# A change to a kernel

A Trainium2 kernel in raw Bass. Each change is traced through the code before it is run; then its result is given, and at the end why.

## The inputs

From the reference program:

~~~python
D_MODEL = 1024
BATCH = 1
SEQ = 512
DEPTH = 2
GRID_W = 64
CTX_LEN = 256
D_FF = 4 * D_MODEL
N_MOD = 6
MLA_HEADS = 8
QK_NOPE = 64
QK_ROPE = 32
QK_DIM = QK_NOPE + QK_ROPE
V_DIM = 64
MLA_WIDTH = MLA_HEADS * V_DIM
Q_LORA = 256
KV_LORA = 128
AXIS_DIM = QK_ROPE // 2
ROPE_THETA = 10000.0
Q_BLOCK = 128
SM_SCALE = 1.0 / math.sqrt(QK_DIM)
CONF_WIDTH = 256
CONF_K = 31
SC_WIDTH = 256
SC_K = 3
MIX_WIDTH = MLA_WIDTH + CONF_WIDTH + SC_WIDTH
Q_END = Q_LORA
KV_START = Q_END
KV_END = KV_START + KV_LORA
ROPE_END = KV_END + QK_ROPE
CONF_END = ROPE_END + 2 * CONF_WIDTH
IN_WIDTH = CONF_END + 3 * SC_WIDTH
EPS = 1e-6
DEPTH_2 = 1
HEAD_DIM = 64
ROPE_DIMS = HEAD_DIM // 4
ROPE_THETA_2 = 500000.0
NORM_EPS = 1e-6
NEG_INF = -1e30
NSA_HEADS = 8
NSA_KV_GROUPS = 2
NSA_Q_PER_KV = NSA_HEADS // NSA_KV_GROUPS
CMP_BLOCK = 32
CMP_STRIDE = 16
CMP_HIDDEN = 256
SLC_BLOCK = 64
SLC_TOPN = 16
FORCE_SCORE = 1e3
WIN = 512
NSA_QBLOCK = 64
DIL_PATTERNS = ((128, 1), (512, 4), (2048, 16))
def setup_inputs(seed=0):
    out = dict(first_inputs(seed))
    for name, value in second_inputs(seed + 1).items():
        if name != "x":
            out[name + "_2"] = value
    return out
def setup_inputs(seed=0):
    import zlib
    import numpy as np
    out = dict(_drawn_inputs(seed))
    spreads = {}
    factors = {'g_q': 4.124,
     'conf_dw_b': 3.534,
     'conf_ln_b': 4.733,
     'norm1_g_2': 4.546,
     'nsa_q_norm_2': 8.0,
     'nsa_k_norm_2': 8.0,
     'cmp_pe_k_2': 6.522,
     'dil_q_norm_2': 8.0,
     'dil_k_norm_2': 8.0,
     'cmp_pe_v_2': 6.922,
     'norm2_g_2': 8.0}
    for name, (base, spread) in spreads.items():
        noise = np.random.default_rng([zlib.crc32(name.encode()), seed]).standard_normal(out[name].shape)
        drawn = base * np.exp(spread * noise) if base else spread * noise
        out[name] = __import__('jax').numpy.asarray(drawn.astype(out[name].dtype))
    for name, factor in factors.items():
        out[name] = (out[name] * factor).astype(out[name].dtype)
    return out
~~~

## The kernel

This version passes the check below. Parts that the changes do not touch are left out, as marked.

~~~python
from contextlib import ExitStack
import numpy as np
import concourse.bass as bass
from concourse import mybir
ALU = mybir.AluOpType
ACT = mybir.ActivationFunctionType
AX = mybir.AxisListType
F32 = mybir.dt.float32
FR = mybir.dt.float32r
U32 = mybir.dt.uint32
EPS = 1e-6
NEG = -1e30
LAT = (0, 512)
MOMENTS = (0, 192, 512)
# ... lines 15 to 20 stand in the diff
C_N1, C_N2, C_QN, C_KN, C_DQ, C_DK = 0, 8, 16, 17, 20, 23
UW = 16 + 512 + 16 + 256 + 16
Z_KINDS = ["kv", "kr", "q0", "q1", "g0", "a0", "g1", "a1", "h0", "c0", "h1", "c1", "b0", "b1"]
Z2_KINDS = ["kvc0", "kvc1", "q0", "q1", "q2", "q3", "ks", "kw"]
NAT = [slice(128 * i, 128 * i + 128) for i in range(4)]
STRIDED = [slice(a, 512, 4) for a in range(4)]
PART_OF = {event: part for part, events in {
    "att_products": ("k_mm", "q_mm", "v_mm", "rot", "scores", "turned", "values", "pair", "turned_sums", "center"),
    "sparse_products": ("hid_mm", "hidt_mm", "kz_mm", "vcm_mm", "gate_mm", "bones", "rot2", "bs_mm", "bt_mm", "ns_mm", "nt_mm", "no_mm"),
# ... lines 30 to 36 stand in the diff
    "sparse_evicted": ("bs_exp", "ptc", "ns_exp", "ns_turned", "yn"),
    "dilated_evicted": ("mg", "ds_exp", "ds_turned", "yd"),
    "route_evicted": ("qp", "keys", "g_exp", "chosen", "g"),
    "mix_evicted": ("z_act", "m_hi", "y", "relu", "act_hi", "down0"),
    "peer_evicted": ("gelu", "w_hi", "pd0"),
# ... lines 42 to 48 stand in the diff
    "head_rows": ("rope_scaled", "rope_sin", "rope_cos", "rope_add", "blocks"),
    "sparse_rows": ("bs_masked", "bs_max", "bs_less", "bs_sum", "bs_recip", "bs_gate", "bs_gated", "bs_ready",
# ... lines 51 to 57 left out
class Signal:
    def __init__(self, sem, step):
        self.sem, self.step, self.value, self.at = sem, step, 0, {}
# ... lines 61 to 63 left out
class Engine:
    def __init__(self, k, e):
        self.k, self.e, self.seen, self.recent, self.split_to = k, e, {}, None, -1
    def wait_ge(self, name, key):
        if self.k.counting:
            return
        part = PART_OF.get(name, name)
        s = self.k.signals[part]
        value = s.at[name, key]
        if self.seen.get(part, 0) < value:
            self.seen[part] = value
            self.e.wait_ge(s.sem, value)
    def done(self, name, key, step=1):
        part = PART_OF.get(name, name)
        s = self.k.signals.get(part)
        if s is None:
            s = self.k.signals[part] = Signal(self.k.nc.alloc_semaphore(f"s_{part}"), step)
        s.value += step
        assert self.k.counting or s.at[name, key] == s.value, (name, key)
        s.at[name, key] = s.value
        if step == 1:
            self.recent = (name, key)
        return s.sem, step
# ... lines 87 to 94 left out
class Ring:
    def __init__(self, bufs):
        self.bufs, self.at = bufs, {}
        self.begin()
    def begin(self):
        self.free, self.held = [(i, ()) for i in range(len(self.bufs))], {}
    def take(self, eng, key, *ends):
        i, before = self.free.pop(0)
        for end in before:
            eng.wait_ge(*end)
        self.at[key] = self.bufs[i]
        if ends:
            self.free.append((i, ends))
        else:
            self.held[key] = i
        return self.bufs[i]
    def give(self, key, *ends):
        self.free.append((self.held.pop(key), ends))
    def of(self, key):
        return self.at.get(key, self.bufs[0])
class Linear:
    def __init__(self, name, nslab, K, ncol, segs, hh, hl, ready, ends, side=1, order=None):
        self.name, self.nslab, self.K, self.ncol, self.hh, self.hl = name, nslab, K, ncol, hh, hl
        self.segs = segs if callable(segs) else lambda c: segs
        self.ready, self.ends, self.side, self.order = ready, ends, side, order or list(range(K))
# ... lines 120 to 132 left out
class Room:
    def __init__(self, nc, at):
        self.nc, self.at = nc, at
    def tensor(self, name, shape, dt=F32):
# ... lines 137 to 139 left out
        t = self.nc.alloc_sbuf_tensor_at(name, shape, dt, offset=self.at)
        self.at += (size + 31) // 32 * 32
        return t
def memory(k, nc, io):
    base = Room(nc, (nc.sbuf_base + 63) // 64 * 64)
    new = base.tensor
# ... lines 146 to 151 stand in the diff
    k.WKV = nc.alloc_sbuf_tensor_at("WKV", [128, 1024], F32, offset=base.at)
    k.td = [new(f"TD{i}", [128, 768]) for i in range(2)]
    k.rs = [new(f"RS{i}", [128, 768]) for i in range(2)]
    k.epsc = new("epsc", [128, 1])
    k.ident = new("ident", [128, 128])
    k.ones = new("ones", [128, 128])
# ... lines 158 to 162 left out
    k.cols = [new(f"cols{i}", [128, 165]) for i in range(2)]
    k.MODs = [new(f"MODs{i}", [128, 48, 2]) for i in range(2)]
    k.mrow = [new(f"mrow{i}", [128, 256]) for i in range(2)]
    k.csil = new("csil", [128, 48])
    k.AB = new("AB", [128, 6, 8, 2])
# ... lines 168 to 176 left out
    k.U = new("U", [128, 2, UW])
    k.CH = new("CH", [128, 2, UW])
    k.g2 = [new(f"G2{i}", [128, 768]) for i in range(2)]
    k.AHm = nc.alloc_sbuf_tensor_at("AHm", [128, 4, 768], FR, offset=r.at)
    k.ALm = nc.alloc_sbuf_tensor_at("ALm", [128, 4, 768], FR, offset=r.at + 12288)
# ... lines 182 to 189 stand in the diff
    k.V = new("V", [128, 6, 512])
    k.qr = [new(f"QR{i}", [96, 768]) for i in range(2)]
# ... lines 192 to 280 left out
def plan_slabs(k, io):
    plan = []
    mods = [[("mod", l, s) for s in range(25)] for l in range(2)]
    k.mods = {}
    def put(name, i, src):
        plan.append((name, i, True, src))
    def mod(m):
        if m[2] < 24:
            plan.append((m[0:2], m[2], False, io["w_mod"][m[1], m[2]]))
    def woven(name, n, src, rest, each):
        for i in range(n):
            put(name, i, src(i))
            now = [rest.pop(0) for _ in range(min(each(i), len(rest)))]
# ... lines 294 to 301 stand in the diff
        woven(("w_o", l), 4, lambda s: io["w_o"][l, s], rest, lambda s: 1)
        rest = mods[1] if l == 0 else []
        for g in range(8):
            woven(("up", l, g), 2, lambda s: io["w1"][l, 2 * g + s], rest, lambda s: min(g, 1))
            woven(("down", l, g), 2, lambda s: io["w2"][l, 2 * g + s], rest, lambda s: min(g, 1))
    def plain(name, n, src):
# ... lines 308 to 331 left out
    k.slab_of = {(name, i): n for n, (name, i, _, _) in enumerate(plan)}
    k.split_at = [n for n, p in enumerate(plan) if p[2]]
    k.ordinal = {n: i for i, n in enumerate(k.split_at)}
    k.slab_end = {}
def both(l):
    return [LAT, CTX] if l == 0 else [LAT]
def which(s0):
    return 0 if s0 < 512 else 1
def landed_slab(n):
# ... lines 341 to 371 stand in the diff
    if n >= len(k.plan) or not k.plan[n][2] or n <= act.split_to or n in quarters_of(k):
        return
# ... lines 374 to 381 stand in the diff
        return
# ... lines 383 to 399 stand in the diff
        p = k.psum.take(pe, ("mod", l, s))
        w = place_of(k, n)[:, :].rearrange("p (k n) -> p k n", k=8)
        pe.wait_ge("csil", 0)
        pe.wait_ge(*landed_slab(n))
        for kk in range(8):
            q = 32 * (kk % 4)
            mm = pe.e.matmul(p[q:q + 32, 0:256], k.csil[:, 2 * kk:2 * kk + 32], w[:, kk, :], start=(kk < 4), stop=(kk >= 4),
                             tile_position=(0, q))
        mm.then_inc(*pe.done("mod_mm", (l, s)))
    for q in mod_closes(l, s):
        tensor_mod_close(k, pe, l, q)
def tensor_mod_close(k, pe, l, s):
# ... lines 412 to 418 stand in the diff
    if s == 24:
        return
# ... lines 421 to 432 stand in the diff
        vector_mod_close(k, dve, l, q)
def vector_mod_close(k, dve, l, s):
    p, o = k.psum.of(("mod", l, s)), B_MOD + 2 * s
    dve.wait_ge("mod_col", (l, s))
    m = k.MODs[l][:, 2 * s:2 * s + 2, :]
    dve.e.tensor_reduce(m, p[:, 512:768].rearrange("p (c g r) -> p c r g", c=2, g=4)[:, :, 0:2, :], AX.X,
                        ALU.add).then_inc(*dve.done("mod_sum", (l, s)))
    dve.wait_ge("mod_sum", (l, s))
    dve.e.tensor_tensor(
        m, m, k.cols[l][:, o:o + 2].rearrange("p (c v) -> p c v", v=1).broadcast_to([128, 2, 2]),
        ALU.add).then_inc(*dve.done("mod_set", (l, s)))
def vector_scales(k, dve, l, dst, m, g, plus):
    dve.wait_ge("mod_set", (l, 4 * m + 3))
    for v in range(2):
        dve.e.scalar_tensor_tensor(k.AB[:, dst, :, v], k.MODs[l][:, 8 * m:8 * m + 8, v], plus, k.cols[l][:, g:g + 8],
                                   ALU.add, ALU.mult).then_inc(*dve.done("scale", (l, dst, v)))
def vector_scale_squares(k, dve, l, d):
# ... lines 450 to 456 stand in the diff
        out = {}
# ... lines 458 to 464 stand in the diff
                n = k.slab_of[L.name, c // L.per]
                wh, wl = split_views(k, n, L.K)
                if c not in out:
                    out[c] = ring.take(pe, (L.name, c), *L.ends(c))
                if n not in quarters_of(k):
                    pe.wait_ge("slab_lo", n)
                k.slab_end[n] = (L.name, c)
                cs = slice(128 * (c % L.per), 128 * (c % L.per) + 128)
                for kk in part:
                    first, last = kk == L.order[0], kk == L.order[-1]
                    if n in quarters_of(k):
                        q = 4 * kk // L.K
                        pe.wait_ge("slab_lo", (n, q) if q < 3 else n)
                    pe.wait_ge(*L.ready(kk))
                    for (s0, sn) in L.segs(c):
                        o, z = out[c][:, s0:s0 + sn], slice(s0, s0 + sn)
                        pe.e.matmul(o, wh[:, kk, cs], L.hh[:, kk, z], start=first, stop=False)
                        pe.e.matmul(o, wh[:, kk, cs], L.hl[:, kk, z], start=False, stop=False)
                        mm = pe.e.matmul(o, wl[:, kk, cs], L.hh[:, kk, z], start=False, stop=last)
                if kk == L.order[-1]:
                    mm.then_inc(*pe.done("chunk", (L.name, c)))
        for c in g:
            yield c
        while mods:
            tensor_mod(k, pe, *mods.pop(0)[1:])
def scalar_linear(k, act, L):
    for begun, g in L.groups():
        mods = [m for s in begun for m in k.mods[L.name, s]] + (mods if not begun else [])
        for s in begun:
            scalar_split(k, act, k.slab_of[L.name, s])
# ... lines 495 to 502 left out
def vector_linear(k, dve, L):
    for begun, g in L.groups():
        mods = [m for s in begun for m in k.mods[L.name, s]] + (mods if not begun else [])
# ... lines 506 to 515 left out
def scalar_square(k, act, name, c, src, a, b, squares=None):
    t = (squares or k.TA).take(act, (name, c), ("stat", (name, c)))
    act.e.activation(t[:, a:b], src[:, a:b], ACT.Square).then_inc(*act.done("square", (name, c)))
def scalar_square_summed(k, act, name, c, src, a, b):
    t = k.TA.take(act, (name, c), ("sq_sum", (name, c + 1)) if c < 6 else ("stat", (name, c)))
    act.e.activation(t[:, a:b], src[:, a:b], ACT.Square).then_inc(*act.done("square", (name, c)))
def vector_square_sum(k, dve, name, c, a, b):
    t, before = k.TA.of((name, c)), k.TA.of((name, c - 1))
    dve.wait_ge("square", (name, c))
    if c > 1:
        dve.wait_ge("sq_sum", (name, c - 1))
    dve.e.tensor_tensor(t[:, a:b], t[:, a:b], before[:, a:b], ALU.add).then_inc(*dve.done("sq_sum", (name, c)))
def tensor_stat_sum(k, pe, name, segs, ring=None):
    ring = ring or k.psum
    p = ring.take(pe, ("stat", name), ("rstd_ln", name))
    for c in (6, 7):
        t = k.TA.of((name, c))
        pe.wait_ge(*(("sq_sum", (name, 6)) if c == 6 else ("square", (name, 7))))
        for (s0, sn) in segs:
            mm = pe.e.matmul(p[:, s0:s0 + sn], k.ones[:, :], t[:, s0:s0 + sn], start=(c == 6), stop=(c == 7))
        mm.then_inc(*pe.done("stat", (name, c)))
def tensor_stat(k, pe, name, c, n, segs, ring=None, squares=None, keep=False):
    ring, squares = ring or k.psum, squares or k.TA
    if c == 0:
        ring.take(pe, ("stat", name))
    p, t = ring.of(("stat", name)), squares.of((name, c))
    pe.wait_ge("square", (name, c))
    for (s0, sn) in segs:
        mm = pe.e.matmul(p[:, s0:s0 + sn], k.ones[:, :], t[:, s0:s0 + sn], start=(c == 0), stop=(c == n - 1))
    mm.then_inc(*pe.done("stat", (name, c)))
    if c == n - 1 and not keep:
        ring.give(("stat", name), ("rstd_ln", name))
def scalar_rstd(k, act, name, n, D, segs, ring, *ends):
    scalar_rstd_log(k, act, name, n, D, segs, ring, *ends)
    scalar_rstd_root(k, act, name, segs)
def scalar_rstd_log(k, act, name, n, D, segs, ring, *ends):
    a, b = span(segs)
    p = ring.of(("stat", name))
    r = k.RS.take(act, name, *ends)
    act.wait_ge("stat", (name, n - 1))
    act.e.activation(r[:, a:b], p[:, a:b], ACT.Ln, bias=k.epsc[:, 0:1], scale=1.0 / D).then_inc(*act.done("rstd_ln", name))
def scalar_rstd_root(k, act, name, segs):
    a, b = span(segs)
# ... lines 559 to 566 stand in the diff
            act.wait_ge("norm_t", (name, c, s0))
            for end in free:
                act.wait_ge(*end)
            if shift:
                act.e.activation(hh[:, c, z], t[:, z], ACT.Identity, bias=shift(c, s0)).then_inc(
# ... lines 572 to 578 stand in the diff
            z = slice(s0, s0 + sn)
            b = shift(c, s0) if shift else 0.0
            dve.wait_ge("norm_hi", (name, c, s0))
            for end in free:
                dve.wait_ge(*end)
            i = dve.e.scalar_tensor_tensor(hl[:, c, z], t[:, z], b, hh[:, c, z].bitcast(F32), ALU.add, ALU.subtract)
# ... lines 585 to 597 stand in the diff
    return "norm_t", (name, n - 1, segs[-1][0])
def scalar_y_squares(k, act, y, d, c, segs):
    a, b = span(segs)
    act.wait_ge("scale", (y[1], d, 1))
    over = ("sq_sum", (y, c + 1)) if c < 6 and d == 1 else ("moments", (y, c))
    t = k.TA.take(act, ("yy", y, c), over)
    act.e.activation(t[:, a:b], k.Y[:, c, a:b], ACT.Square).then_inc(*act.done("square", ("yy", y, c)))
    if c < 7 and d == 1:
        t = k.RS.take(act, ("gy", y, c), over)
        for (s0, sn) in segs:
            z, v = slice(s0, s0 + sn), which(s0)
            i = act.e.activation(t[:, z], k.Y[:, c, z], ACT.Square, scale=k.AB[:, d, c, v:v + 1])
        i.then_inc(*act.done("square", ("gy", y, c)))
def vector_xy(k, dve, y, d, c, segs):
    dve.wait_ge("scale", (y[1], d, 1))
    t = k.TD.take(dve, ("xy", y, c), ("sq_sum", (y, c + 1)) if c < 6 else ("moments", (y, c)))
    for (s0, sn) in segs:
# ... lines 615 to 619 left out
    i.then_inc(*dve.done("xy", (y, c)))
def vector_sums(k, dve, y, c, a, b, all_three):
    sums = (("xy", k.TD), ("yy", k.TA), ("gy", k.RS))
    dve.wait_ge("xy", (y, c))
    if all_three:
        dve.wait_ge("square", ("yy", y, c))
        dve.wait_ge("square", ("gy", y, c))
    if c > 1:
        dve.wait_ge("sq_sum", (y, c - 1))
    for kind, ring in sums if all_three else sums[0:1]:
        t, before = ring.of((kind, y, c)), ring.of((kind, y, c - 1))
        i = dve.e.tensor_tensor(t[:, a:b], t[:, a:b], before[:, a:b], ALU.add)
    i.then_inc(*dve.done("sq_sum", (y, c)))
def tensor_moments(k, pe, y, d, l, segs):
    p = k.psum.take(pe, ("moments", y), ("summed", y))
    pe.wait_ge("scale_sq", (l, d))
    for c in (6, 7):
        if c == 6:
            pe.wait_ge("sq_sum", (y, 6))
        for m, o in enumerate(MOMENTS):
            if c == 7:
                pe.wait_ge(*(("xy", (y, 7)) if m == 2 else ("square", ("yy", y, 7))))
            src = k.TD.of(("xy", y, c)) if m == 2 else k.RS.of(("gy", y, 6)) if m == 1 and c == 6 else k.TA.of(("yy", y, c))
            for (s0, sn) in segs:
                v, n, z = which(s0), sn // 4, o + s0 // 4
                w = k.AB[:, (4 + d // 2, d)[m - 1], 7, v:v + 1].broadcast_to([128, 32]) if c == 7 and m > 0 else k.ones[:, 0:32]
                for q in range(4):
                    mm = pe.e.matmul(p[32 * q:32 * q + 32, z:z + n], w, src[:, s0 + n * q:s0 + n * q + n],
                                     start=(c == 6 and m != 1 and s0 == 0), stop=(c == 7 and m > 0 and s0 == segs[-1][0]),
                                     tile_position=(0, 32 * q))
        mm.then_inc(*pe.done("moments", (y, c)))
def tensor_moment(k, pe, y, l, c, segs):
    p = k.psum.of(("moments", y))
    pe.wait_ge("scale_sq", (l, 3))
    pe.wait_ge("square", ("yy", y, c))
    for m, o in enumerate(MOMENTS if c > 5 else MOMENTS[0:2]):
        if m == 2:
            pe.wait_ge(*(("sq_sum", (y, 6)) if c == 6 else ("xy", (y, 7))))
        src = (k.TD.of(("xy", y, c)) if m == 2 else k.TA.of(("yy", y, c)))
        for (s0, sn) in segs:
# ... lines 660 to 667 left out
def tensor_rows(k, pe, names, i, segs):
    p, t = k.psum.take(pe, ("rows", names[i]), ("rstd", names[i])), k.TA.of(("roots", names[0]))
    pe.wait_ge(("inverse1", "inverse2")[i], names[0])
    n, o = sum(sn for _, sn in segs) // 4, 192 * (1 - i)
    for q in range(4):
        mm = pe.e.matmul(p[:, 256 * q:256 * q + n], k.ident[:, 32 * q:32 * q + 1].broadcast_to([128, 128]), t[:, o:o + n],
                         start=True, stop=True)
    mm.then_inc(*pe.done("rows_mm", names[i]))
def scalar_roots(k, act, names, segs, slab, ss):
# ... lines 677 to 684 left out
    act.e.activation(t[:, 576:576 + n], ss[:, 0:n], ACT.Sqrt, bias=k.epsc[:, 0:1],
                     scale=1.0 / 1024).then_inc(*act.done("root2", y))
    for name in names:
        r = k.RS.take(act, name, norm_end(name, 8, segs))
        act.wait_ge("rows_mm", name)
        rows = k.psum.of(("rows", name))[:, :].rearrange("p (q n) -> p q n", q=4)
        for (s0, sn) in segs:
            i = act.e.activation(r[:, s0:s0 + sn].rearrange("p (q n) -> p q n", q=4), rows[:, :, s0 // 4:(s0 + sn) // 4], ACT.Copy)
        i.then_inc(*act.done("rstd", name))
def vector_roots(k, dve, names, segs, xx, ss):
# ... lines 695 to 704 left out
    dve.e.scalar_tensor_tensor(u, p[:, MOMENTS[2]:MOMENTS[2] + n], 2.0, u, ALU.mult, ALU.add).then_inc(*dve.done("gains", (y, 1)))
# ... lines 706 to 708 left out
    dve.e.tensor_tensor(ss[:, 0:n], u, xx[:, 0:n], ALU.add).then_inc(*dve.done("summed", y))
    dve.wait_ge("root2", y)
    dve.e.reciprocal(t[:, 0:n], t[:, 576:576 + n]).then_inc(*dve.done("inverse2", y))
def vector_add_norm_split(k, dve, names, slab, segs, gain, scale, shift, hh, hl, *free):
# ... lines 713 to 715 left out
    def low(c):
        u = k.TD.of((x, c))
        for (s0, sn) in segs:
            z = slice(s0, s0 + sn)
            dve.wait_ge("norm_hi", (x, c, s0))
            for end in free:
                dve.wait_ge(*end)
            i = dve.e.scalar_tensor_tensor(hl[:, c, z], u[:, z], shift(c, s0) if shift else 0.0, hh[:, c, z].bitcast(F32),
                                           ALU.add, ALU.subtract)
        i.then_inc(*dve.done("norm_lo", (x, c)))
    def scaled(c):
        t = k.TD.take(dve, (y, c), ("x_new", (y, c)))
        dve.wait_ge("rstd", y)
        for (s0, sn) in segs:
# ... lines 730 to 732 left out
    def added(c):
        dve.wait_ge("norm_t", (y, c, segs[-1][0]))
        dve.e.tensor_tensor(k.X[:, c, a:b], k.X[:, c, a:b], k.TD.of((y, c))[:, a:b], ALU.add).then_inc(
# ... lines 736 to 739 left out
    for c in range(8):
        u = k.TD.take(dve, (x, c), ("norm_lo", (x, c)))
        dve.wait_ge("rstd", x)
        dve.wait_ge("x_new", (y, c))
        for (s0, sn) in segs:
            z = slice(s0, s0 + sn)
            dve.e.scalar_tensor_tensor(u[:, z], k.X[:, c, z], scale(c, s0), rx[:, z], ALU.mult, ALU.mult).then_inc(
# ... lines 747 to 752 left out
def vector_norm_in_place(k, dve, name, src, segs, gain, key):
    a, b = span(segs)
    r = k.RS.of(name)
    dve.wait_ge("rstd", name)
# ... lines 757 to 759 left out
def sync_start(k, sp, io):
    sp.e.dma_start(k.X[:, :, 0:512], io["xT"]).then_inc(*sp.landed("x_lat"))
    sp.e.dma_start(k.X[:, :, 512:768], io["ctxT"]).then_inc(*sp.landed("x_ctx"))
def pool_start(k, pool, io):
    pool.e.dma_start(k.ident[:, :], io["ident"]).then_inc(*pool.landed("ident"))
    pool.e.dma_start(k.ones[:, :], io["ones"]).then_inc(*pool.landed("ones"))
    for i in range(2):
        pool.e.dma_start(k.cols[i][:, :], io["cols"][i]).then_inc(*pool.landed(f"cols{i}"))
# ... lines 768 to 772 left out
def vector_start(k, dve):
    dve.e.memset(k.epsc[:, :], EPS).then_inc(*dve.done("eps", 0))
    dve.e.memset(k.csil[:, :], 0.0).then_inc(*dve.done("csil_zeroed", 0))
    dve.wait_ge("eps", 0)
    for name in ("cols0", "cols1", "cols2", "cosM", "sinM", "x_lat", "x_ctx"):
        dve.wait_ge(name, 0)
    dve.wait_ge("ident", 0)
    dve.e.tensor_tensor(k.fold[:, :], k.ident[:, 0:64], k.ident[:, 64:128], ALU.add).then_inc(*dve.done("fold", 0))
# ... lines 781 to 788 stand in the diff
    act.wait_ge("cols1", 0)
# ... lines 790 to 823 stand in the diff
    return lambda c, s0: k.MODs[l][:, 8 * m + c, which(s0):which(s0) + 1]
def padded(buf, c, s0, sn):
# ... lines 826 to 829 left out
def z_linear(k, l):
    return Linear(("w_in", l), 7, 8, 256, lambda c: [LAT, CTX] if c < 2 else both(l), k.HH, k.HL,
# ... lines 832 to 838 stand in the diff
                tensor_stat(k, pe, ("qn", l), j, 2, segs, None, k.ZS)
        if c == 7:
# ... lines 841 to 843 left out
            pe.e.matmul(p[0:96, 0:512], k.rotM[:, :], k.KR[:, 0:512], start=True, stop=True).then_inc(*pe.done("rot", (l, "k")))
def scalar_z(k, act, l):
# ... lines 846 to 853 stand in the diff
        kind, p = Z_KINDS[c], k.psum.of((L.name, c))
        if kind[0] in "ac":
# ... lines 856 to 858 left out
        act.wait_ge("chunk", (L.name, c))
# ... lines 860 to 880 left out
        if kind == "g1":
            rows = [(("kvn", l), 128, [LAT, CTX], ("kv_normed", l)), (("qn", l), 256, both(l), ("q_normed", l))]
            for name, D, segs, end in rows:
                scalar_rstd_log(k, act, name, 1 if D == 128 else 2, D, segs, k.psum, end)
            for name, D, segs, end in rows:
                scalar_rstd_root(k, act, name, segs)
def vector_z(k, dve, l):
    if l == 1:
# ... lines 889 to 900 stand in the diff
    L = z_linear(k, l)
    for c in vector_linear(k, dve, L):
# ... lines 903 to 909 left out
        dve.wait_ge("chunk", (L.name, c))
        dve.wait_ge("z_act", (l, Z_KINDS[c - 1]))
        dve.wait_ge("zeroed", (l, 1))
        for (s0, sn) in L.segs(c):
# ... lines 914 to 942 left out
    scored, turned, outs, pairs, head, done = [], [], [], [], [], 0
# ... lines 944 to 997 left out
def tensor_att(k, pe, l):
    segs = both(l)
    if l == 0:
        tensor_mod_close(k, pe, 0, 21)
    for kind, u in att_order(l):
# ... lines 1003 to 1027 left out
        elif kind == "values":
# ... lines 1029 to 1034 left out
            for b in range(nb):
                for half in range(2):
                    t = nb * half + b
                    mm = pe.e.matmul(o[64 * half:64 * half + 64, q0:q0 + 128], k.V[:, k0 // 128 + t, 64 * h:64 * h + 64],
                                     ptb[:, 128 * t:128 * t + 128], start=(b == 0), stop=(b == nb - 1),
                                     tile_position=(0, 64 * half))
# ... lines 1041 to 1043 left out
        elif kind == "pair":
# ... lines 1045 to 1047 left out
            for (s0, sn) in segs:
                for half in range(2):
                    mm = pe.e.matmul(p[64 * half:64 * half + 64, s0:s0 + sn], k.fold[:, :],
                                     k.OT.of((l, 2 * u + half))[:, s0:s0 + sn], start=True, stop=True,
                                     tile_position=(0, 64 * half))
# ... lines 1053 to 1055 left out
            for q in range(nq):
                for half in range(2):
                    n = nq * (2 * u + half) + q
                    mm = pe.e.matmul(p[64 * half:64 * half + 64, 128 * q:128 * q + 128],
                                     k.MX[:, 1, n:n + 1].broadcast_to([128, 64]), k.ident[:, :], start=True, stop=True,
                                     tile_position=(0, 64 * half))
# ... lines 1062 to 1082 left out
    segs = both(l)
# ... lines 1084 to 1087 left out
        for (s0, sn) in (LAT, CTX):
# ... lines 1089 to 1094 left out
        for (s0, sn) in segs:
# ... lines 1096 to 1104 left out
def scalar_att(k, act, l):
    segs = both(l)
    a, b = span(segs)
    act.wait_ge(*z_linear(k, l).end)
    for kind, u in att_order(l):
# ... lines 1110 to 1112 left out
        elif kind == "head":
            h, part = u
# ... lines 1115 to 1121 left out
            elif part == 1:
                qb = k.QR.take(act, (l, h), end)
                act.wait_ge("q_mm", (l, h))
                act.e.activation(qb[:, a:b], k.psum.of(("qh", l, h))[0:96, a:b], ACT.Copy,
                                 scale=SM).then_inc(*act.done("q_head", (l, h)))
# ... lines 1127 to 1168 left out
    segs = both(l)
# ... lines 1170 to 1272 left out
    return k.slab_of[name, max(i for n, i in k.slab_of if n == name)] + 2
def tensor_mix(k, pe, l):
    segs = both(l)
# ... lines 1276 to 1294 left out
    segs = both(l)
# ... lines 1296 to 1298 left out
        for (s0, sn) in segs:
# ... lines 1300 to 1305 left out
    L = o_linear(k, l)
# ... lines 1307 to 1324 left out
        U = up_linear(k, l, g)
# ... lines 1326 to 1351 left out
    segs = both(l)
# ... lines 1353 to 1356 left out
        dve.e.tensor_copy(k.ACC[:, 0:192], k.td[1][:, 256:448]).then_inc(*dve.done("xx_kept", 1))
    for c in range(4, 8):
        for (s0, sn) in segs:
# ... lines 1360 to 1369 left out
    L = o_linear(k, l)
# ... lines 1371 to 1382 left out
        U = up_linear(k, l, g)
# ... lines 1384 to 1508 left out
        for kk in range(8):
# ... lines 1510 to 1539 left out
    L = z2_linear(k)
# ... lines 1541 to 1551 left out
        p, rows = k.psn.take(pe, "gates", ("gate", 0)), k.GIT
# ... lines 1553 to 1558 left out
    L = z2_linear(k)
# ... lines 1560 to 1599 left out
    L = z2_linear(k)
# ... lines 1601 to 1649 left out
    elif i in (5, 6):
# ... lines 1651 to 1672 left out
    elif i in (4, 5, 6):
# ... lines 1674 to 1689 left out
    elif i in (5, 6):
# ... lines 1691 to 1745 left out
        L = dqk_linear(k, hp)
# ... lines 1747 to 1963 left out
    L = mg_linear(k)
# ... lines 1965 to 2131 left out
    def low(c):
        dve.wait_ge("um_hi", c)
        dve.e.scalar_tensor_tensor(k.HL2[:, c, :], k.UP[:, c, :], 0.5, k.HH2[:, c, :].bitcast(F32), ALU.mult,
                                   ALU.subtract).then_inc(*dve.done("um_lo", c))
# ... lines 2136 to 2168 left out
    L = q_linear(k)
# ... lines 2170 to 2402 left out
def sync_early(k, sp, io):
    route = route_order()
    base = k.slab_of[("u", 0), 0]
# ... lines 2406 to 2461 left out
        L = p_linear(k, g)
# ... lines 2463 to 2475 left out
        L = p_linear(k, g)
# ... lines 2477 to 2515 left out
def sync_late(k, sp, io):
    for n in range(k.slab_of[("u", NPRE - 1), 0] + 5, len(k.plan)):
        sync_send(k, sp, n)
    for c in range(8):
        if c >= 4:
            sp.wait_ge(f"out{c % 4}", c - 4)
        sp.wait_ge("x_out", c)
        sp.e.dma_start(io["out"][:, c, :], k.X[:, c, 0:512]).then_inc(*sp.landed(f"out{c % 4}", c))
    for c in range(4, 8):
        sp.wait_ge(f"out{c % 4}", c)
# ... lines 2526 to 2564 left out
def pool_program(k, pool, io):
# ... lines 2566 to 2572 left out
    pool_queries(k, pool, io)
    pool_early(k, pool, io)
# ... lines 2575 to 2581 stand in the diff
    sync_early(k, sp, io)
    sync_late(k, sp, io)
def rings(k):
    k.rings = []
    def ring(bufs):
        k.rings.append(Ring(bufs))
        return k.rings[-1]
    k.psum = ring(k.ps)
    k.psw, k.psn = ring(k.ps[0:2]), ring([p[:, z:z + 512] for p in k.ps[2:4] for z in (0, 512)])
    k.TA, k.TD, k.RS = ring(k.ta), ring(k.td), ring(k.rs)
# ... lines 2592 to 2599 left out
def build(nc, io):
# ... lines 2601 to 2605 left out
    for k.counting in (True, False):
        for ring in k.rings:
# ... lines 2608 to 2611 left out
        pe, act, dve, pool, sp = engines = [Engine(k, e) for e in queues]
# ... lines 2613 to 2674 left out
def lay_out(a):
# ... lines 2676 to 2682 left out
    cols = []
# ... lines 2684 to 2686 left out
        cols.append(np.concatenate([columns(a[n][l]) for n in ("g_pre_mix", "g_post_mix", "g_pre_mlp", "g_post_mlp", "g_q", "g_kv",
                                                              "conf_dw_b", "conf_ln_g", "conf_ln_b", "g_branch")]
                                   + [cw, sw, columns(a["b_mod"][l])], 1))
# ... lines 2690 to 2699 left out
    order = (ch(256) + list(range(320, 416)) + list(range(320, 352)) + ch(0) + ch(128)
# ... lines 2701 to 2710 left out
    order = half(512) + half(640) + half(576) + half(704)
# ... lines 2712 to 2767 left out
~~~

## The check

Each version is built for the chip and then run in the instruction-level simulator with its race detector on. The run must end, and the outputs must be finite and agree with the reference within bounds. A version can fail by a data race, a semaphore race, a deadlock, NaN or inf, wrong values, a read of memory that it has not written, or a refusal by the build. The simulator fills memory that was never written with NaN and refuses most reads of bytes that still belong to an earlier tile. The race detector takes semaphore waits and drains, with what follows from them, as order. Queue order serves between TensorE's matmuls and transposes, except in the row-tile case below; on another engine it does not order a compute instruction's write after an earlier compute instruction's read, whatever the distance. It also counts as data races, when nothing orders them, two engines on one PSUM bank and 32-partition quadrant, reads included; two matmuls from different row tiles of one tiling mode into one bank and quadrant; and two Pool instructions in which different Q7 cores both read or both write the same 16 partitions, the cores being counted from each operand's start partition. A wait on an engine's compute instruction covers its earlier compute instructions. Most reads of SBUF or PSUM bytes last written under another tensor's name are refused, padding included.

## Change 1, to the kernel above

~~~diff
--- before.py
+++ after.py
@@ -15,6 +15,7 @@
 CTX = (512, 256)
 SLAB = 2048
 NPRE = 22
+FIRST = (0, 4, 1, 5, 2, 6, 3, 7)
 SM = 1.0 / float(np.sqrt(np.float64(96)))
 G_PRE, G_POST, G_PRE2, G_POST2, G_Q, G_KV, DW_B, LN_G, LN_B, G_BR, CW, SW, B_MOD = (
     0, 8, 16, 24, 32, 34, 35, 37, 39, 41, 49, 111, 117)
@@ -30,7 +31,7 @@
     "dilated_products": ("ds_mm", "dt_mm", "do_mm"),
     "route_products": ("keys_mm", "chosen_mm", "g_mm"),
     "mod_products": ("mod_mm", "mod_col"),
-    "rms_rows": ("square", "rstd_ln", "xx", "rstd", "root1", "root2"),
+    "rms_rows": ("square", "rstd_ln", "xx", "roots", "rstd", "root1", "root2"),
     "sums": ("moments", "rows_mm"),
     "att_evicted": ("k_head", "q_head", "v", "p_exp", "p_turned", "o_out", "sum_rows", "silu"),
     "heads_evicted": ("kvc", "rope_raw", "rope_sq", "rope_ln", "rope_rstd", "vsw", "gate_rows", "gate", "dv", "hid_rows", "hid", "kz", "vcm"),
@@ -42,7 +43,7 @@
     "merge_evicted": ("y_hi", "um_hi"),
     "zeros": ("eps", "csil_zeroed", "fold", "zeroed", "kv_zeroed", "pc_zeroed", "kd_zeroed"),
     "scaled": ("scale", "scale_sq", "gains", "cols_scaled", "mod_sum", "mod_set"),
-    "normed": ("norm_t", "norm_lo", "x_new", "sq_sum", "xy", "inverse1", "inverse2", "summed", "xx_kept", "kv_normed", "q_normed", "branch"),
+    "normed": ("x_sq", "norm_t", "norm_lo", "x_new", "sq_sum", "xy", "inverse1", "inverse2", "summed", "xx_kept", "kv_normed", "q_normed", "branch"),
     "convolved": ("tap", "conv", "centered", "conf_normed"),
     "att_rows": ("row_max", "recip", "o_scaled", "rope_s", "rope_c", "roped", "kr_copy"),
     "mix_rows": ("z_dve", "m_lo", "relu_sq", "act_lo", "down"),
@@ -146,6 +147,7 @@
     k.X = new("X", [128, 8, 768])
     k.Y = new("Y", [128, 8, 768])
     k.stage = [new(f"stage{i}", [128, SLAB]) for i in range(2)]
+    at = base.at
     k.WH = [new(f"WH{i}", [128, SLAB], FR) for i in range(2)]
     k.WL = [new(f"WL{i}", [128, SLAB], FR) for i in range(2)]
     k.ta = [new(f"TA{i}", [128, 768]) for i in range(2)]
@@ -182,8 +184,8 @@
     h = Room(nc, z.at)
     k.HH = h.tensor("HH", [128, 8, 768], FR)
     k.HL = h.tensor("HL", [128, 8, 768], FR)
-    k.first = k.stage + [nc.alloc_sbuf_tensor_at(f"first{n}", [128, SLAB], F32, offset=z.at + 8192 * (n - 2))
-                         for n in range(2, 8)]
+    k.first = [nc.alloc_sbuf_tensor_at(f"first{n}", [128, SLAB], F32, offset=(at + 8192 + 16384 * n if n < 2 else
+                                                                          z.at + 8192 * (n - 2))) for n in range(8)]
     new = Room(nc, z.at).tensor
     k.WQ = new("WQ", [128, 2, 768])
     k.tda = [new(f"TDa{i}", [96, 512]) for i in range(2)]
@@ -294,8 +296,8 @@
             k.mods[name, i] = now
             for m in now:
                 mod(m)
-    for m in mods[0][0:8]:
-        mod(m)
+    for s in FIRST:
+        mod(mods[0][s])
     for l in range(2):
         rest = mods[0][8:] if l == 0 else []
         woven(("w_in", l), 7, lambda s: io["w_in"][l, s], rest, lambda s: 2)
@@ -341,31 +343,31 @@
     return f"first{n}" if n < 8 else f"slab{n % 2}", n
 def place_of(k, n):
     return k.first[n] if n < 8 else k.stage[n % 2]
+def buffer_free(k, o):
+    return ("chunk", k.slab_end[k.split_at[o - 2]]) if o >= 2 else ("mod_mm", (0, FIRST[1]))
 def sync_send(k, sp, n):
     if n >= len(k.plan):
         return
     name, i, split, src = k.plan[n]
-    if n in (8, 9):
-        sp.wait_ge("mod_mm", (0, n - 8))
-    elif n >= 10:
+    if n >= 10:
         if k.plan[n - 2][2]:
             sp.wait_ge("slab_lo", n - 2)
         else:
             sp.wait_ge("mod_mm", k.plan[n - 2][0][1:] + (k.plan[n - 2][1],))
     sp.e.dma_start(place_of(k, n)[:, 0:src.shape[-1]], src).then_inc(*sp.landed(*landed_slab(n)))
 def quarters_of(k):
-    return [k.slab_of[name] for name in ((("down", 0, 0), 0), (("down", 1, 0), 0), (("w_in", 1), 2), ("win2", 2))]
+    return [k.slab_of[name] for name in ((("w_in", 0), 0), (("down", 0, 0), 0), (("down", 1, 0), 0), (("w_in", 1), 2), ("win2", 2))]
 def scalar_split_quarter(k, act, n, i):
     act.split_to = n
     o, z = k.ordinal[n], slice(512 * i, 512 * i + 512)
     act.wait_ge(*landed_slab(n))
-    act.wait_ge("chunk", k.slab_end[k.split_at[o - 2]])
+    act.wait_ge(*buffer_free(k, o))
     act.e.activation(k.WH[o % 2][:, z], k.stage[n % 2][:, z], ACT.Copy).then_inc(*act.done("slab_hi", (n, i)))
 def vector_split_quarter(k, dve, n, i):
     dve.split_to = n
     o, z = k.ordinal[n], slice(512 * i, 512 * i + 512)
     dve.wait_ge("slab_hi", (n, i))
-    dve.wait_ge("chunk", k.slab_end[k.split_at[o - 2]])
+    dve.wait_ge(*buffer_free(k, o))
     dve.e.tensor_tensor(k.WL[o % 2][:, z], k.stage[n % 2][:, z], k.WH[o % 2][:, z].bitcast(F32),
                         ALU.subtract).then_inc(*dve.done("slab_lo", n if i == 3 else (n, i)))
 def scalar_split(k, act, n):
@@ -374,8 +376,7 @@
     act.split_to = n
     w, o = k.plan[n][3].shape[-1], k.ordinal[n]
     act.wait_ge(*landed_slab(n))
-    if o >= 2:
-        act.wait_ge("chunk", k.slab_end[k.split_at[o - 2]])
+    act.wait_ge(*buffer_free(k, o))
     act.e.activation(k.WH[o % 2][:, 0:w], k.stage[n % 2][:, 0:w], ACT.Copy).then_inc(*act.done("slab_hi", n))
 def vector_split(k, dve, n):
     if n >= len(k.plan) or not k.plan[n][2] or n <= dve.split_to or n in quarters_of(k):
@@ -383,17 +384,16 @@
     dve.split_to = n
     w, o = k.plan[n][3].shape[-1], k.ordinal[n]
     dve.wait_ge("slab_hi", n)
-    if o >= 2:
-        dve.wait_ge("chunk", k.slab_end[k.split_at[o - 2]])
+    dve.wait_ge(*buffer_free(k, o))
     dve.e.tensor_tensor(k.WL[o % 2][:, 0:w], k.stage[n % 2][:, 0:w], k.WH[o % 2][:, 0:w].bitcast(F32),
                         ALU.subtract).then_inc(*dve.done("slab_lo", n))
 def split_views(k, n, K):
     i, w = k.ordinal[n] % 2, k.plan[n][3].shape[-1]
     return (k.WH[i][:, 0:w].rearrange("p (k n) -> p k n", k=K), k.WL[i][:, 0:w].rearrange("p (k n) -> p k n", k=K))
 def mod_closes(l, s):
-    if s == 0 or (l, s) in ((0, 8), (0, 22)):
-        return []
-    return [6, 7] if (l, s) == (0, 7) else [s - 1]
+    return [] if s == 0 or (l, s) == (0, 22) or (l == 0 and s <= 8) else [s - 1]
+def mod_turn(l, s):
+    return FIRST.index(s) if l == 0 and s < 8 else s
 def tensor_mod(k, pe, l, s):
     if s < 24:
         n = k.slab_of[("mod", l), s]
@@ -412,7 +412,7 @@
     p = k.psum.of(("mod", l, s))
     pe.wait_ge("mod_row", (l, s))
     for j in range(2):
-        mm = pe.e.transpose(p[:, 512 + 128 * j:640 + 128 * j], k.mrow[s % 2][:, 128 * j:128 * j + 128], k.ident[:, :])
+        mm = pe.e.transpose(p[:, 512 + 128 * j:640 + 128 * j], k.mrow[mod_turn(l, s) % 2][:, 128 * j:128 * j + 128], k.ident[:, :])
     mm.then_inc(*pe.done("mod_col", (l, s)))
     k.psum.give(("mod", l, s), ("mod_set", (l, s)))
 def scalar_mod(k, act, l, s):
@@ -421,12 +421,12 @@
     scalar_split(k, act, k.slab_of[("mod", l), s] + 1)
     p = k.psum.of(("mod", l, s))
     act.wait_ge("mod_mm", (l, s))
-    if (l, s) >= (0, 2):
-        act.wait_ge("mod_col", (l, s - 2) if s >= 2 else (l - 1, s + 22))
-    act.e.activation(k.mrow[s % 2][:, :], p[:, 0:256], ACT.Copy).then_inc(*act.done("mod_row", (l, s)))
+    i = mod_turn(l, s)
+    if (l, i) >= (0, 2):
+        before = (l, i - 2) if i >= 2 else (l - 1, i + 22)
+        act.wait_ge("mod_col", (0, FIRST[before[1]]) if before < (0, 8) else before)
+    act.e.activation(k.mrow[mod_turn(l, s) % 2][:, :], p[:, 0:256], ACT.Copy).then_inc(*act.done("mod_row", (l, s)))
 def vector_mod(k, dve, l, s):
-    if (l, s) == (0, 6):
-        vector_split(k, dve, 8)
     if s < 24:
         vector_split(k, dve, k.slab_of[("mod", l), s] + 1)
     for q in mod_closes(l, s):
@@ -450,7 +450,7 @@
     dve.wait_ge("scale", (l, d, 1))
     dve.e.tensor_tensor(k.AB[:, 4 + d // 2, :, :], k.AB[:, d, :, :], k.AB[:, d, :, :], ALU.mult).then_inc(
         *dve.done("scale_sq", (l, d)))
-def tensor_linear(k, pe, L, ring=None):
+def tensor_linear(k, pe, L, ring=None, between=None):
     ring = ring or k.psum
     for begun, g in L.groups():
         mods = [m for s in begun for m in k.mods[L.name, s]] + (mods if not begun else [])
@@ -458,7 +458,9 @@
         each = len(g) > 1 and (L.K == 8 or len(g) == 4)
         parts = [L.order] if len(g) == 1 else [[kk] for kk in L.order] if each else [L.order[:-1], L.order[-1:]]
         for part in parts:
-            if len(g) == 2 and len(part) == 1 and part[0] == L.order[L.K // 2]:
+            if between and g[0] == 0:
+                between(k, pe, part[0])
+            if len(g) == 2 and len(part) == 1 and part[0] == L.order[6 if between else L.K // 2]:
                 while mods:
                     tensor_mod(k, pe, *mods.pop(0)[1:])
             for c in g:
@@ -559,8 +561,10 @@
     r = k.RS.of(name)
     act.wait_ge("rstd_ln", name)
     act.e.activation(r[:, a:b], r[:, a:b], ACT.Exp, scale=-0.5).then_inc(*act.done("rstd", name))
-def scalar_norm_split(k, act, name, n, segs, shift, hh, *free):
+def scalar_norm_split(k, act, name, n, segs, shift, hh, *free, between=None):
     for c in range(n):
+        if between:
+            between(k, act, c)
         for (s0, sn) in segs:
             z = slice(s0, s0 + sn)
             t = k.TD.of((name, c))
@@ -572,7 +576,7 @@
                     *act.done("norm_hi", (name, c, s0)))
             else:
                 act.e.activation(hh[:, c, z], t[:, z], ACT.Copy).then_inc(*act.done("norm_hi", (name, c, s0)))
-def vector_norm_split(k, dve, name, src, segs, scale, shift, hh, hl, *free):
+def vector_norm_split(k, dve, name, src, segs, scale, shift, hh, hl, *free, between=None):
     def low(c):
         t = k.TD.of((name, c))
         for (s0, sn) in segs:
@@ -585,13 +589,17 @@
         i.then_inc(*dve.done("norm_lo", (name, c)))
     r = k.RS.of(name)
     for c, s in enumerate(src):
+        early = between and c > 0 and c % 2 == 0
+        if early:
+            low(c - 1)
+            between(k, dve, c)
         t = k.TD.take(dve, (name, c), ("norm_lo", (name, c)))
         dve.wait_ge("rstd", name)
         for (s0, sn) in segs:
             z = slice(s0, s0 + sn)
             dve.e.scalar_tensor_tensor(t[:, z], s[:, z], scale(c, s0), r[:, z], ALU.mult, ALU.mult).then_inc(
                 *dve.done("norm_t", (name, c, s0)))
-        if c > 0:
+        if c > 0 and not early:
             low(c - 1)
     low(len(src) - 1)
 def norm_end(name, n, segs):
@@ -781,8 +789,27 @@
     for t in (k.U, k.CH):
         op = dve.e.memset(t[:, :, :], 0.0)
     op.then_inc(*dve.done("zeroed", (0, 1)))
-    for s in range(8):
-        vector_mod(k, dve, 0, s)
+    for c in range(1, 8, 2):
+        t = k.TD.take(dve, (("x", 0), c), ("stat", (("x", 0), c)))
+        dve.e.tensor_tensor(t[:, :], k.X[:, c, :], k.X[:, c, :], ALU.mult).then_inc(*dve.done("x_sq", c))
+    vector_first_pair(k, dve, 0)
+    for i in range(2):
+        vector_split_quarter(k, dve, 8, i)
+def vector_first_pair(k, dve, j):
+    z = slice(2 * j, 2 * j + 2)
+    for s in (j, 4 + j):
+        vector_mod_close(k, dve, 0, s)
+    dve.wait_ge("mod_set", (0, 4 + j))
+    for v in range(2):
+        op = dve.e.scalar_tensor_tensor(k.AB[:, 0, z, v], k.MODs[0][:, 8 + 2 * j:10 + 2 * j, v], 1.0,
+                                        k.cols[0][:, G_PRE + 2 * j:G_PRE + 2 * j + 2], ALU.add, ALU.mult)
+    op.then_inc(*dve.done("scale", (0, 0, j)))
+def vector_first(k, dve, c):
+    if c == 2:
+        for i in (2, 3):
+            vector_split_quarter(k, dve, 8, i)
+    vector_first_pair(k, dve, c // 2)
+    dve.wait_ge("scale", (0, 0, c // 2))
 def scalar_start(k, act):
     act.wait_ge("eps", 0)
     act.wait_ge("cols0", 0)
@@ -790,34 +817,70 @@
     act.wait_ge("cT", 0)
     act.wait_ge("csil_zeroed", 0)
     act.e.activation(k.csil[:, 0:16], k.cT[:, :, :].rearrange("p k v -> p (k v)"), ACT.Silu).then_inc(*act.done("csil", 0))
+    act.e.preload_act_table_set("natural_log")
     act.wait_ge("x_lat", 0)
     act.wait_ge("x_ctx", 0)
-    for c in range(8):
+    for c in range(0, 8, 2):
         scalar_square(k, act, ("x", 0), c, k.X[:, c, :], 0, 768)
-        if c % 2 == 1:
-            scalar_mod(k, act, 0, c // 2)
-    scalar_rstd(k, act, ("x", 0), 8, 1024, [LAT, CTX], k.psum, norm_end(("x", 0), 8, [LAT, CTX]))
+    p = k.psum.of(("stat", ("x", 0)))
+    t, r = k.RS.take(act, "xx", ("xx_kept", 0)), k.RS.take(act, ("x", 0), norm_end(("x", 0), 8, [LAT, CTX]))
+    act.wait_ge("stat", (("x", 0), 7))
+    act.e.activation(t[:, 192:384], p[:, 0:192], ACT.Ln, bias=k.epsc[:, 0:1], scale=1.0 / 1024).then_inc(
+        *act.done("rstd_ln", ("x", 0)))
+    act.wait_ge("rstd_ln", ("x", 0))
+    act.e.activation(t[:, 192:384], t[:, 192:384], ACT.Exp, scale=-0.5).then_inc(*act.done("roots", 0))
+    scalar_mod(k, act, 0, 0)
     scalar_mod(k, act, 0, 4)
-    r, p = k.RS.take(act, "xx", ("xx_kept", 0)), k.psum.of(("stat", ("x", 0)))
+    act.wait_ge("rows_mm", ("x", 0))
+    rows = k.psum.of(("rows", ("x", 0)))[:, :].rearrange("p (q n) -> p q n", q=4)
     for (s0, sn) in (LAT, CTX):
-        for q in range(4):
-            z, n = slice(32 * q, 32 * q + 32), sn // 4
-            i = act.e.activation(r[z, s0 // 4:s0 // 4 + n], p[z, s0 + n * q:s0 + n * q + n], ACT.Copy)
-    i.then_inc(*act.done("xx", 0))
-    scalar_mod(k, act, 0, 5)
-    scalar_split(k, act, 8)
-    for s in (6, 7):
+        i = act.e.activation(r[:, s0:s0 + sn].rearrange("p (q n) -> p q n", q=4), rows[:, :, s0 // 4:(s0 + sn) // 4], ACT.Copy)
+    i.then_inc(*act.done("rstd", ("x", 0)))
+    for i in range(2):
+        scalar_split_quarter(k, act, 8, i)
+    act.e.activation(t[:, 0:192], p[:, 0:192], ACT.Copy).then_inc(*act.done("xx", 0))
+def scalar_first(k, act, c):
+    if c == 2:
+        for i in (2, 3):
+            scalar_split_quarter(k, act, 8, i)
+    for s in ((), (1,), (5, 2), (6,), (3,), (7,), (), ())[c]:
         scalar_mod(k, act, 0, s)
+    act.wait_ge("mod_set", (0, c // 2))
 def tensor_start(k, pe):
+    name = ("x", 0)
     pe.wait_ge("ident", 0)
     pe.wait_ge("ones", 0)
+    p = k.psum.take(pe, ("stat", name))
     for c in range(8):
-        tensor_stat(k, pe, ("x", 0), c, 8, [LAT, CTX], keep=True)
-        if c % 2 == 1:
-            tensor_mod(k, pe, 0, c // 2)
-    for s in range(4, 8):
+        t = (k.TD if c % 2 else k.TA).of((name, c))
+        pe.wait_ge(*(("x_sq", c) if c % 2 else ("square", (name, c))))
+        for (s0, sn) in (LAT, CTX):
+            n, z = sn // 4, s0 // 4
+            for q in range(4):
+                mm = pe.e.matmul(p[32 * q:32 * q + 32, z:z + n], k.ones[:, 0:32], t[:, s0 + n * q:s0 + n * q + n],
+                                 start=(c == 0 and s0 == 0), stop=(c == 7 and s0 > 0), tile_position=(0, 32 * q))
+        mm.then_inc(*pe.done("stat", (name, c)))
+    for s in (0, 4):
         tensor_mod(k, pe, 0, s)
-    k.psum.give(("stat", ("x", 0)), ("xx", 0))
+    for s in (0, 4):
+        tensor_mod_close(k, pe, 0, s)
+    k.psum.give(("stat", name), ("xx", 0))
+    p = k.psum.take(pe, ("rows", name), ("rstd", name))
+    pe.wait_ge("roots", 0)
+    for q in range(4):
+        mm = pe.e.matmul(p[:, 256 * q:256 * q + 192], k.ident[:, 32 * q:32 * q + 1].broadcast_to([128, 128]),
+                         k.RS.of("xx")[:, 192:384], start=True, stop=True)
+    mm.then_inc(*pe.done("rows_mm", name))
+    tensor_mod(k, pe, 0, 1)
+    tensor_mod_close(k, pe, 0, 1)
+    tensor_mod(k, pe, 0, 5)
+def tensor_first(k, pe, kk):
+    closed = {1: 5, 2: 2, 3: 6, 4: 3, 5: 7}
+    begun = {1: 2, 2: 6, 3: 3, 4: 7}
+    if kk in closed:
+        tensor_mod_close(k, pe, 0, closed[kk])
+    if kk in begun:
+        tensor_mod(k, pe, 0, begun[kk])
 def gain_of(k, d):
     return lambda c, s0: k.AB[:, d, c, which(s0):which(s0) + 1]
 def shift_of(k, l, m):
@@ -832,7 +895,7 @@
                   lambda kk: ("norm_lo", (("x", l), kk)), lambda c: [z_event(l, Z_KINDS[c])], 4 if l else 2)
 def tensor_z(k, pe, l):
     segs = both(l)
-    for c in tensor_linear(k, pe, z_linear(k, l)):
+    for c in tensor_linear(k, pe, z_linear(k, l), None, None if l else tensor_first):
         if c == 6:
             tensor_stat(k, pe, ("kvn", l), 0, 1, [LAT, CTX], None, k.ZS)
             for j in range(2):
@@ -846,8 +909,7 @@
     if l == 1:
         act.wait_end("layer0", "pe")
     else:
-        act.wait_ge("mod_set", (0, 7))
-        scalar_norm_split(k, act, ("x", 0), 8, [LAT, CTX], shift_of(k, 0, 0), k.HH)
+        scalar_norm_split(k, act, ("x", 0), 8, [LAT, CTX], shift_of(k, 0, 0), k.HH, between=scalar_first)
     L = z_linear(k, l)
     for c in scalar_linear(k, act, L):
         a, b = span(L.segs(c))
@@ -889,12 +951,10 @@
         dve.wait_end("layer0", "pe", "act")
         dve.e.memset(k.U[:, :, :], 0.0).then_inc(*dve.done("zeroed", (l, 0)))
         dve.e.memset(k.CH[:, :, :], 0.0).then_inc(*dve.done("zeroed", (l, 1)))
-    if l == 0:
-        vector_scales(k, dve, 0, 0, 1, G_PRE, 1.0)
-        dve.wait_ge("scale", (0, 0, 1))
-        dve.wait_ge("mod_set", (0, 7))
+    else:
+        dve.wait_ge("scale", (0, 0, 0))
         vector_norm_split(k, dve, ("x", 0), [k.X[:, c, :] for c in range(8)], [LAT, CTX], gain_of(k, 0), shift_of(k, 0, 0),
-                          k.HH, k.HL)
+                          k.HH, k.HL, between=vector_first)
         dve.wait_ge("xx", 0)
         dve.wait_ge("norm_lo", (("x", 0), 7))
         dve.e.tensor_copy(k.td[1][:, 256:448], k.RS.of("xx")[:, 0:192]).then_inc(*dve.done("xx_kept", 0))
@@ -2575,7 +2635,7 @@
     pool_late(k, pool, io)
 def sync_program(k, sp, io):
     sync_start(k, sp, io)
-    for n in (0, 1, 2, 3, 4, 5, 8, 6, 7):
+    for n in (0, 1, 8, 2, 3, 4, 5, 6, 7):
         sync_send(k, sp, n)
     for n in range(9, k.slab_of[("u", 0), 0] + 3):
         sync_send(k, sp, n)
~~~

### Trace

1. The hunks in order.
- FIRST gives the order 0,4,1,5,2,6,3,7 for the first eight mod slabs.
- "roots" joins `rms_rows`, and "x_sq" joins `normed`.
- `at` is recorded; first0 and first1 move onto WH1 and WL1, and stage0/1 become free for slabs 8 and 9.
- `buffer_free` replaces the `o >= 2` guards, and `sync_send` drops its wait for n = 8, 9.
- `quarters_of` gains slab 8.
- `mod_closes` is empty for l = 0, s <= 8, and `mod_turn` picks the mrow buffer.
- `tensor_linear` gets `between`, and its mods move to kk = 6 when it is given; the norm splits get `between`.
- `vector_start`, `scalar_start` and `tensor_start` are rewritten with folded statistics; `vector_first`, `scalar_first` and `tensor_first` are new.
- `tensor_z`, `scalar_z` and `vector_z` pass these on, and slab 8 is sent third.

2. Do first0/first1 overlap live bytes? `at` is the start of WH0 and each slab takes 2048*4 = 8192 bytes. WH0 is at +0, WH1 at +8192, WL0 at +16384, WL1 at +24576. first0 is at +8192 and first1 at +8192+16384 = +24576, hence WH1 and WL1. The first writer of WH1/WL1 has ordinal 1 and waits on `("mod_mm", (0, FIRST[1]))`, which is mod 4, plan index 1. PE matmuls complete in order, so mod 0 is covered too. The `buffer_free` line closes it.

3. Slabs 8 and 9 go to stage0 and stage1, which no mod slab below 8 uses now. n = 10 waits `slab_lo` of 8, signalled by quarter 3 under key n. With K = 8, q = 4*kk//8 covers kk = 2q and 2q+1, which are the 512 columns of each quarter. No gap here.

4. The folded statistic: for c = 0..7, segments go to columns 0:128 and 128:192 of one bank, in four column tiles. `start` is set only for c = 0, s0 = 0. Under the Trainium skill's PSUM page, that clears the bits of the bank in the written quadrant, so the c = 0 CTX matmul overwrites and later ones add. The values are sound. TD's odd chunks are waited for by "x_sq", TA's even ones by "square".

5. Closing of mods: PE closes 0, 4, 1 in `tensor_start`, then 5, 2, 6, 3, 7 at kk = 1..5. DVE closes pairs (0,4), (1,5), (2,6), (3,7). The sequences agree. The mrow turn: mod 1 (turn 2) waits mod_col of FIRST[0], mod 5 that of FIRST[1]. Sound.

6. PSUM slots. `k.psum = ring(k.ps)`; the buffers are at least 1024 columns wide, as `ps[2:4]` is cut at 512 and rows reach 256*3+192 = 960. Two banks each of eight leaves at most four slots. The ring is a FIFO: `self.free.pop(0)`, and a take with ends is appended at once. By hand:
- stat takes 0, mod 0 takes 1, mod 4 takes 2: free [3].
- close 0, close 4, give stat: [3,1,2,0].
- rows takes 3 and is appended: [1,2,0,3].
- mod 1 takes 1 and is given back: [2,0,3,1].
- mod 5 takes 2 and is held: [0,3,1].

7. Does the FIFO survive `tensor_linear`? z_linear passes 2 as `side` for l = 0. The group builder is in left-out lines, but the passing code's `len(g) == 2` branch and the new `g[0] == 0` hook fit a first group [0, 1] with parts [[0], [1], ..., [7]].
- kk = 0: `between` has no entry. `ring.take(pe, (L.name, c), *L.ends(c))` gives chunk 0 slot 0 (waiting xx) and chunk 1 slot 3 (waiting rstd). Both are appended with their z events: [1, 0(z of chunk 0), 3(z of chunk 1)].
- kk = 1: close 5 appends 2: [1,0,3,2]. mod 2 takes 1 after mod_set (0,1): [0,3,2].
- kk = 2: close 2 appends 1: [0,3,2,1]. `begun[2]` = 6, so `tensor_mod(k, pe, 0, 6)` calls `k.psum.take`, which pops slot 0 with `z_event(0, "kv")`.

8. Can that wait be met? `take` runs `eng.wait_ge(*end)` on PE. The event releases chunk 0's PSUM, and the consumers in `scalar_z` and `vector_z` first do `wait_ge("chunk", (L.name, c))`. Chunk 0's increment is issued only at `kk == L.order[-1]`, kk = 7, later on the same PE queue. PE therefore waits for something only its own later instructions allow. ACT at c = 3 waits mod_mm (0,6), which never comes, so ACT reaches no chunk eviction either.

9. Would PE already have seen that value? `seen` is raised only by an earlier PE wait on that part; before this point PE has waited only on start and norm events and on mod_set. Evictions of Z chunks come after chunk 0 in any case, so the semaphore cannot be that high.

10. Is the reading of the ring contradicted by the old code? In it, all eight mods are closed and stat given before the group, so free is [3,1,2,0]. Chunks take 3 and 1, and mods 8 and 9 take 2 and 0 at kk = 4. Exactly two slots are needed mid-group, and the FIFO reaches no chunk slot. The new code takes four more mods (2, 6, 3, 7) there beside a held mod 5. Slots 2 and 1 are returned, but behind the chunks' entries in the queue.

11. Could PE reach kk = 2? At kk = 1, mod_row (0,5) comes from ACT at c = 2, and mod_set (0,1) from DVE's pair 1, which needs mod_col (0,1), already issued. norm_lo of chunk 1 is made by `low(c - 1)` before `between` at c = 2. So PE arrives at kk = 2 and stops. In the counting pass `wait_ge` returns early, so the builder's own pass does not trip.

12. Other places: `preload_act_table_set` is a builder call whose rules the printed lines do not show. The scale keys (0, 0, j) still include (0, 0, 1), so lookups by the old key resolve. The xx copy reads the same PSUM on ACT before chunk 0 overwrites it, under slot 0's ("xx", 0) end. Nothing there precedes the stop.

13. Weighing: the cycle at kk = 2 holds on every schedule, because the slot rotation is fixed in program order. The remaining doubt lies in the left-out group builder and buffer count. The forecast is a deadlock, with PE waiting to reuse chunk 0's PSUM slot for mod 6 before chunk 0 has been finished.

Verdict before the run: it deadlocks (chance of passing: 8 in 100).

### Result

The version read memory that it had not written, or went out of bounds.

~~~text
RuntimeError: Attempt to read data for sbuf tensor TD1_61 (id: 18) accessed memory that's uninitialized
~~~

## Trying a fix

`vector_start` takes TD slots for squares under keys `(("x", 0), c)`, and `vector_norm_split` takes the same keys again. `Ring.begin` keeps `at`, so PE, likely emitted before DVE, looks up the norm's slots from the counting pass. Squares 1, 3, 5, 7 go to TD0, TD1, TD0, TD1, while norm chunks alternate from TD0, so every odd one is TD1. PE thus reads TD1 at c = 1 before any write. The squares need their own keys.

Two further slips follow. Mod 6 takes chunk 0's queued slot (steps 7 and 8), so the first group must hold its slots until finished. `first2` to `first7` cover HH and HL exactly, but mods now overlap the norm: `first5` to `first7` move to idle Y, and HH chunk 0 waits for mod 1.

~~~diff
--- before.py
+++ after.py
@@ -186,5 +186,6 @@
     k.HL = h.tensor("HL", [128, 8, 768], FR)
     k.first = [nc.alloc_sbuf_tensor_at(f"first{n}", [128, SLAB], F32, offset=(at + 8192 + 16384 * n if n < 2 else
-                                                                          z.at + 8192 * (n - 2))) for n in range(8)]
+                                                                          z.at + 8192 * (n - 2) if n < 5 else
+                                                                          at - 81920 + 8192 * n)) for n in range(8)]
     new = Room(nc, z.at).tensor
     k.WQ = new("WQ", [128, 2, 768])
@@ -468,5 +469,5 @@
                 wh, wl = split_views(k, n, L.K)
                 if c not in out:
-                    out[c] = ring.take(pe, (L.name, c), *L.ends(c))
+                    out[c] = ring.take(pe, (L.name, c), *(() if between and g[0] == 0 else L.ends(c)))
                 if n not in quarters_of(k):
                     pe.wait_ge("slab_lo", n)
@@ -486,4 +487,6 @@
                 if kk == L.order[-1]:
                     mm.then_inc(*pe.done("chunk", (L.name, c)))
+                    if between and g[0] == 0:
+                        ring.give((L.name, c), *L.ends(c))
         for c in g:
             yield c
@@ -791,5 +794,5 @@
     op.then_inc(*dve.done("zeroed", (0, 1)))
     for c in range(1, 8, 2):
-        t = k.TD.take(dve, (("x", 0), c), ("stat", (("x", 0), c)))
+        t = k.TD.take(dve, ("x_sq", c), ("stat", (("x", 0), c)))
         dve.e.tensor_tensor(t[:, :], k.X[:, c, :], k.X[:, c, :], ALU.mult).then_inc(*dve.done("x_sq", c))
     vector_first_pair(k, dve, 0)
@@ -841,4 +844,6 @@
     act.e.activation(t[:, 0:192], p[:, 0:192], ACT.Copy).then_inc(*act.done("xx", 0))
 def scalar_first(k, act, c):
+    if c == 0:
+        act.wait_ge("mod_mm", (0, 1))
     if c == 2:
         for i in (2, 3):
@@ -853,5 +858,5 @@
     p = k.psum.take(pe, ("stat", name))
     for c in range(8):
-        t = (k.TD if c % 2 else k.TA).of((name, c))
+        t = k.TD.of(("x_sq", c)) if c % 2 else k.TA.of((name, c))
         pe.wait_ge(*(("x_sq", c) if c % 2 else ("square", (name, c))))
         for (s0, sn) in (LAT, CTX):
~~~

Separate keys make PE read the slots DVE squared into. With four PSUM slots, chunks 0 and 1 hold 0 and 3, and mods 2, 6, 3, 7, 8, 9 alternate over 1 and 2, each waiting only on a closed mod. Y holds exactly three slabs, 24576 bytes, ending where stage0 starts, and HL is no longer aliased. Risks are an early use of Y in left-out lines, later groups that are not single chunks, and another hidden race. Chance of passing: 76 in 100.

The patched version passed the check.

The run confirms that separate keys remove the unwritten read; it was not run on a chip. The patch cures that fault. No run tested the held slots, the move to Y or HH chunk 0's wait alone. The group sizes, the four PSUM slots, Y being idle and PE's place in the emission order rest on left-out lines. Given up: HH chunk 0's overlap with mod 1's matmuls, and early queueing of the first two chunks' slots.

## Why change 1 failed

The deciding rule is in the code: `at` holds one buffer per key, and `Ring.begin` resets `free` and `held` but not `at`, so `of` gives the buffer of the latest `take`, whichever event was awaited. In the earlier kernel the squares lived in `k.TA`, so only the norm used that key in `k.TD`. A chip would be harmed too, since the code makes the sum use the wrong bytes whatever a checker says (not run).

The trace in hindsight. The forecast of failure held, but its kind was wrong. Step 4 checked the event of "TD's odd chunks are waited for by "x_sq"" but assumed that `of((name, c))` gives the buffer which that event filled. Setting the `take` in `vector_start` beside the one in `vector_norm_split`, and reading `begin`, would have shown the shared key. Its "The values are sound" is false.

The deadlock of steps 6 to 13 follows from the printed ring if there are four slots and a first group of two chunks, but lies after the first statistic; the run stopped before it. Step 9's list of PE's earlier waits is incomplete: PE has also waited on `mod_row` and `slab_lo`. Its conclusion stands, because no eviction of chunk 0 can come before chunk 0's own increment.

Step 2 asked only about `first0` and `first1`. `first5` starts where HL starts and holds mod 6's slab, which PE reads at kk = 2, after HL chunk 0 is written. No run showed this overlap by itself.

To carry over. When a change puts a second kind of tile into a keyed ring, list every `take` of that ring with its key and check that each `of` can only find the buffer that the awaited event wrote, here also across a counting pass that leaves the map filled. When it also lets two phases overlap, list again every pair of tensors that share bytes across them.
